# A change to a kernel

A Trainium2 kernel in raw Bass. Each change is traced through the code before it is run; then its result is given, and at the end why.

## The inputs

From the reference program:

~~~python
D_MODEL = 1024
BATCH = 1
SEQ = 1024
DEPTH = 1
DEC_BATCH = 8
DEC_SEQ = 8
PAST_LEN = 1024
PAGE_SIZE = 128
D_MIX = D_MODEL
HEAD_DIM = 64
H_GLA = (3 * D_MIX) // (8 * HEAD_DIM)
GLA_DK = HEAD_DIM // 2
GLA_DV = HEAD_DIM
GLA_LR = 16
GLA_GATE_NORM = 16.0
GLA_CHUNK = 64
GLA_W = H_GLA * GLA_DV
POOL_WIDTH = D_MIX // 4
POOL_WINDOWS = (2, 4, 8, 16)
POOL_GROUP = POOL_WIDTH // 4
POOL_HIST = 16 - 1
H_FOX = (3 * D_MIX) // (8 * HEAD_DIM)
FOX_W = H_FOX * HEAD_DIM
Q_BLOCK = 128
N_META = 16
EPS = 1e-6
SPLIT_SIZES = (H_GLA * GLA_DK, H_GLA * GLA_DK, GLA_W, GLA_LR, GLA_W,
               POOL_WIDTH, POOL_WIDTH,
               FOX_W, FOX_W, FOX_W, H_FOX, FOX_W)
D_IN = sum(SPLIT_SIZES)
SPLIT_IDX = tuple(sum(SPLIT_SIZES[:i + 1]) for i in range(len(SPLIT_SIZES) - 1))
kernel_name = "hymba_gla_pool_fox_step"
_drawn_inputs = setup_inputs
def setup_inputs(seed: int = 0) -> dict:
    key = jax.random.key(seed)
    ks = jax.random.split(key, 24)
    n_pages = PAST_LEN // PAGE_SIZE
    n_used = DEC_BATCH * n_pages
    n_phys = (n_used * 5) // 4
    nrm = jax.random.normal
    page_table = jax.random.permutation(ks[0], n_phys)[:n_used].reshape(DEC_BATCH, n_pages).astype(jnp.int32)
    fox_bias_base = jnp.linspace(1.0, 4.0, H_FOX)[None, :]
    return {
        "x_prompt": nrm(ks[1], (BATCH, SEQ, D_MODEL), jnp.float32),
        "x_sample": nrm(ks[2], (DEC_BATCH, DEC_SEQ, D_MODEL), jnp.float32),
        "cache_fox_k": nrm(ks[3], (DEPTH, n_phys, PAGE_SIZE, H_FOX, HEAD_DIM), jnp.float32),
        "cache_fox_v": nrm(ks[4], (DEPTH, n_phys, PAGE_SIZE, H_FOX, HEAD_DIM), jnp.float32),
        "cache_fox_logf": jax.nn.log_sigmoid(2.0 + 0.5 * nrm(ks[5], (DEPTH, n_phys, PAGE_SIZE, H_FOX), jnp.float32)),
        "state_gla": 0.5 * nrm(ks[6], (DEPTH, DEC_BATCH, H_GLA, GLA_DK, GLA_DV), jnp.float32),
        "state_pool": nrm(ks[7], (DEPTH, DEC_BATCH, POOL_HIST, POOL_WIDTH), jnp.float32),
        "page_table": page_table,
        "meta_tokens": nrm(ks[8], (N_META, D_MODEL), jnp.float32),
        "norm_pre": 1.0 + 0.05 * nrm(ks[9], (DEPTH, D_MODEL), jnp.float32),
        "norm_post": 1.0 + 0.05 * nrm(ks[10], (DEPTH, D_MODEL), jnp.float32),
        "w_in": nrm(ks[11], (DEPTH, D_MODEL, D_IN), jnp.float32) * D_MODEL ** -0.5,
        "gla_w_up": nrm(ks[12], (DEPTH, GLA_LR, H_GLA * GLA_DK), jnp.float32) * GLA_LR ** -0.5,
        "gla_b_gate": 0.1 * nrm(ks[13], (DEPTH, H_GLA * GLA_DK), jnp.float32),
        "gla_norm": 1.0 + 0.05 * nrm(ks[14], (DEPTH, GLA_DV), jnp.float32),
        "pool_w": nrm(ks[15], (DEPTH, 4, POOL_GROUP, POOL_GROUP), jnp.float32) * POOL_GROUP ** -0.5,
        "pool_scale": 1.0 + 0.1 * nrm(ks[16], (DEPTH, POOL_WIDTH), jnp.float32),
        "fox_b_f": fox_bias_base + 0.3 * nrm(ks[17], (DEPTH, H_FOX), jnp.float32),
        "w_out": nrm(ks[18], (DEPTH, D_MIX, D_MODEL), jnp.float32) * D_MIX ** -0.5,
    }
def setup_inputs(seed=0):
    import zlib
    import numpy as np
    out = dict(_drawn_inputs(seed))
    spreads = {}
    factors = {'cache_fox_logf': 3.956}
    for name, (base, spread) in spreads.items():
        noise = np.random.default_rng([zlib.crc32(name.encode()), seed]).standard_normal(out[name].shape)
        drawn = base * np.exp(spread * noise) if base else spread * noise
        out[name] = __import__('jax').numpy.asarray(drawn.astype(out[name].dtype))
    for name, factor in factors.items():
        out[name] = (out[name] * factor).astype(out[name].dtype)
    return out
~~~

## The kernel

This version passes the check below. Parts that the changes do not touch are left out, as marked.

~~~python
from contextlib import ExitStack
import concourse.bass as bass
from concourse import mybir
F32 = mybir.dt.float32
F32R = mybir.dt.float32r
BF16 = mybir.dt.bfloat16
I32 = mybir.dt.int32
ALU = mybir.AluOpType
ACT = mybir.ActivationFunctionType
AX = mybir.AxisListType
P = 128
D = 1024
KT = D // P
SEQ, NMETA = 1024, 16
NB, TS = 8, 8
LP = NMETA + SEQ
NS = NB * TS
NT = LP + NS
TH = NT // 3
NTILE = SEQ // P
# ... lines 21 to 23 left out
PAGE, NPAGE = 128, 8
PAST = PAGE * NPAGE
HIST = 15
CH = 64
# ... lines 28 to 42 left out
CHUNKS += [[(W_FV + P * i, 0, P)] for i in range(3)]
CHUNKS += [[(W_FG + P * i, 0, P)] for i in range(3)]
# ... lines 45 to 71 stand in the diff
    steps = []
    for b in range(NB):
        steps += [("R", ("page_kT", b, g)) for g in range(NPAGE)] + [("S", ("seq", b))]
        if b:
            steps += [("R", (k, b - 1)) for k in ("s_probsT_a", "s_probsT_b", "s_attend", "s_outT")]
# ... lines 77 to 79 left out
    order, given = [], 0
# ... lines 81 to 85 left out
    for n, (j, p) in enumerate(units):
        order += [("S", ("fox", j, 2 * p)), ("S", ("fox", j, 2 * p + 1))]
        mine = []
        if 1 <= n < last:
            upto = round(len(steps) * sum(weight[:n]) / sum(weight))
            mine, given = steps[given:upto], upto
# ... lines 92 to 110 left out
PROJ = [k[1] for k in SUSERS if k[0] == "proj"]
# ... lines 112 to 118 left out
def build(nc, a, o):
    with ExitStack() as ctx:
        def sb(name, shape, dt=F32):
            return ctx.enter_context(nc.sbuf_tensor(name, shape, dt))
        def sem(name):
            return ctx.enter_context(nc.semaphore(name))
        YF = sb("YF", [P, 14 * NT])
        Y = YF[:, 0:8 * NT].rearrange("p (s t) -> p s t", t=NT)
        QK = YF[:, 8 * NT:14 * NT].rearrange("p (s t) -> p s t", t=NT)
        xrows = YF[:, 0:9 * D].rearrange("p (t n) -> p t n", n=D)
        VR = sb("VR", [P, 10, 384])
        ident = sb("ident", [P, P])
# ... lines 131 to 147 left out
        eps = small[:, 13:14]
        one = small[:, 14:15]
        ssq = small[:, 15:24]
# ... lines 151 to 165 left out
        PS = ctx.enter_context(nc.psum_tensor("PS", [P, 8, 512], F32))
        def stage(*tensors):
            with ExitStack() as s:
                return [s.enter_context(nc.sbuf_tensor(n, d, t)) for n, d, t in tensors]
        region_a = ("RA", [P, 6 * NT], F32)
        RA, wr, wh, wl, xh, xl = stage(
# ... lines 172 to 202 left out
        kd_rows = Y[:, 5:7, :].rearrange("p s t -> p (s t)")[:, 0:9 * 192].rearrange("p (b n) -> p b n", n=192)
        kd_meta = QK[0:NMETA, 4, H * P:H * P + 192]
        kd_seq = Y[:, 5:7, :].rearrange("p s t -> p (s t)")[0:NS, 0:NB * 192].rearrange("p (b n) -> p b n", n=192)
        aT = YF[:, 5 * NT + 9 * 192:5 * NT + 9 * 192 + 2 * H * P].rearrange("p (a h t) -> p a h t", a=2, h=H)
        q_heads = [x.rearrange("p (h t) -> p h t", h=H) for x in (QK[:, 4, 0:H * P], q_odd[:, :])]
        gstate_s = QK[:, 5, 0:2 * NB * DV].rearrange("p (g b v) -> p g b v", g=2, b=NB)
# ... lines 209 to 214 stand in the diff
        s_rows = VR[0:96, 9, 0:P]
        nf_d = nc.dram_tensor("minus_F", [NB, H, PAST + TS], F32, kind="Internal").ap()
        d_x = [sem(f"d_x{t}") for t in range(9)]
        d_const, d_poolw = sem("d_const"), sem("d_poolw")
        d_w = [sem("d_w0"), sem("d_w1")]
        d_hist, d_idx, d_lf, d_ptab = sem("d_hist"), sem("d_idx"), sem("d_lf"), sem("d_ptab")
        d_nf, d_fl, d_s0 = sem("d_nf"), sem("d_fl"), sem("d_s0")
        d_out = sem("d_out")
        d_pool_out, d_state_out, d_k_out = sem("d_pool_out"), sem("d_state_out"), sem("d_k_out")
        d_k, d_v = [sem("d_k0"), sem("d_k1")], [sem("d_v0"), sem("d_v1")]
        d_bias = [sem("d_bias0"), sem("d_bias1")]
        d_wo = [sem("d_wo0"), sem("d_wo1")]
        d_post, d_xres, d_y = sem("d_post"), sem("d_xres"), sem("d_y")
        consts_set, pool_step = sem("consts_set"), sem("pool_step")
# ... lines 229 to 234 stand in the diff
        ring_full = sem("ring_full")
        ring_free = [sem("ring_free0"), sem("ring_free1")]
        s_full = sem("s_full")
        s_free = [sem("s_free0"), sem("s_free1")]
        act_step, dve_step = sem("act_step"), sem("dve_step")
        abs_done, ln_done, b_done, e_done, kd_sub, kd_exp = (
            sem("abs_done"), sem("ln_done"), sem("b_done"), sem("e_done"), sem("kd_sub"), sem("kd_exp"))
        zf_done, negF_done, page_scanned, fnew_done = sem("zf_done"), sem("negF_done"), sem("page_scanned"), sem("fnew_done")
        kb_moved = sem("kb_moved")
# ... lines 244 to 250 stand in the diff
        fmax_done = sem("fmax_done")
        wohi_done, wolo_done = sem("wohi_done"), sem("wolo_done")
        yhi_done, ylo_done = sem("yhi_done"), sem("ylo_done")
        zstat_done, z_done, y_done = sem("zstat_done"), sem("z_done"), sem("y_done")
# ... lines 255 to 269 left out
        def thirds(ap):
            return ap.rearrange("p (a t) -> p a t", t=TH)
        def chunk_stored(eng, c):
            eng.wait_ge(in_free[c % 2], c // 2 + 1)
# ... lines 274 to 279 left out
        def s_emptied(eng, user):
            eng.wait_ge(s_free[slot_of(user)], SN[user] + 1)
        def s_ready(eng, user):
            eng.wait_ge(s_full, SF[user] + 1)
# ... lines 284 to 287 left out
        def xcols(t):
            return [(0, P, NMETA + P * t)] if t < NTILE else [(0, NS, LP), (NS, NS + NMETA, 0)]
        def n_of(t):
# ... lines 291 to 298 stand in the diff
            src = ring_ready(eng, key)
            lo, hi = 3 * i, min(3 * i + 3, j + 2)
            full = min(hi, j + 1) - lo
            if full:
                ins = copy(probT[:, u % 2, lo:lo + full, :], src[:, 0:P * full].rearrange("p (b q) -> p b q", q=P))
# ... lines 304 to 309 stand in the diff
        wdst = wr[:, :, :, :]
        w_src = a["w_in"][0].rearrange("(k p) n -> p k n", p=P)
        W_COUNT = []
        for c in range(NCHUNK):
            W_COUNT.append((W_COUNT[c - 2] if c >= 2 else 0) + 16 * len(CHUNKS[c]))
        @block.sync
        def _(sp):
            def load_x(t):
                if t < NTILE:
                    sp.dma_start(xrows[:, t, :], a["x_prompt"][0, P * t:P * t + P, :]).then_inc(d_x[t], 16)
                else:
                    sp.dma_start(xrows[0:NS, t, :], a["x_sample"].rearrange("b t n -> (b t) n")).then_inc(d_x[t], 16)
                    sp.dma_start(xrows[NS:NS + NMETA, t, :], a["meta_tokens"]).then_inc(d_x[t], 16)
            def load_w(c):
                if c == 0:
                    sp.wait_ge(wz, 1)
                if c >= 2:
                    sp.wait_ge(whi_done, c - 1)
                    sp.wait_ge(wlo_done, c - 1)
                for col, at_, n in CHUNKS[c]:
# ... lines 330 to 336 stand in the diff
                    sp.wait_ge(xs_done, 9)
                    sp.wait_ge(xt_full, 9)
                    sp.dma_start(hist_rows, a["state_pool"][0].rearrange("b t c -> (b t) c")).then_inc(d_hist, 16)
                if c == 3:
                    drained(sp, ("logf_rows",))
                    sp.dma_start(o["logf_p"][0, 0, 0:P * NTILE, :].rearrange("(t p) h -> p t h", p=P),
                                 logf_t[:, 0:NTILE, :]).then_inc(d_out, 16)
                    sp.dma_start(o["logf_p"][0, 0, P * NTILE:LP, :], logf_t[0:NMETA, NTILE, :]).then_inc(d_out, 16)
                    sp.dma_start(o["logf_s"][0].rearrange("b t h -> (b t) h"),
                                 logf_t[NMETA:NMETA + NS, NTILE, :]).then_inc(d_out, 16)
# ... lines 347 to 370 left out
                if c == 12:
                    drained(sp, ("state", NCH))
# ... lines 373 to 389 stand in the diff
            def store_rows(which, src, t, done):
                dp, ds = (o["fox_" + which + x].rearrange("z b t h d -> (z b t) (h d)") for x in "ps")
                if t < NTILE:
                    sp.dma_start(dp[P * t:P * t + P], src[:, t, :]).then_inc(done, 16)
                else:
                    sp.dma_start(dp[P * t:LP], src[0:NMETA, t, :]).then_inc(done, 16)
                    sp.dma_start(ds, src[NMETA:NMETA + NS, t, :]).then_inc(done, 16)
# ... lines 397 to 454 left out
        def _(pool):
            g = pool
            n = [0]
            def link(ins):
                n[0] += 1
                ins.then_inc(pool_step, 1)
                g.wait_ge(pool_step, n[0])
# ... lines 462 to 504 left out
            g.memset(one[:, :], 1.0).then_inc(consts_set, 1)
# ... lines 506 to 508 left out
            def w_low(c):
                g.wait_ge(d_w[c % 2], W_COUNT[c])
                g.wait_ge(whi_done, c + 1)
                if c >= 2:
# ... lines 513 to 525 stand in the diff
            link(g.memset(reset[:, 0:1], 0.0))
            link(g.memset(reset[:, NMETA:LP].rearrange("p (c t) -> p c t", t=CH)[:, :, 0:1], 0.0))
            link(g.memset(reset[:, LP:NT].rearrange("p (c t) -> p c t", t=TS)[:, :, 0:1], 0.0))
            g.memset(ones_row, 1.0).then_inc(consts_set, 1)
# ... lines 530 to 536 left out
            g.wait_ge(in_full, NCHUNK)
# ... lines 538 to 540 left out
            g.wait_ge(d_ptab, 16)
# ... lines 542 to 549 stand in the diff
                    page = g.value_load(ptab[0:1, i:i + 1], min_val=0, max_val=a["cache_fox_v"].shape[1] - 1)
                    g.dma_start(pages[u][:, 1, i % NPAGE, :],
                                v_cache[bass.ds(page, 1)].rearrange("a p n -> (a p) n")).then_inc(d_v[u], 16)
                g.dma_start(v_new[:, u, :], VR[NMETA + TS * b:NMETA + TS * b + TS, NTILE, :]).then_inc(d_v[u], 16)
            for k in range(KT):
# ... lines 555 to 557 left out
            for n_, t in enumerate(PROJ):
                g.wait_ge(yhi_done, n_ + 1)
# ... lines 560 to 563 left out
        def _(act):
            n = [0]
            def link(ins):
                n[0] += 1
                ins.then_inc(act_step, 1)
                act.wait_ge(act_step, n[0])
            for dst, src in ((gpre[:, :], a["norm_pre"][0].rearrange("(k p) -> p k", p=P)),
# ... lines 571 to 575 left out
                             (bfox[:, :], a["fox_b_f"][0].rearrange("(p a) -> p a", a=1)),
# ... lines 577 to 599 stand in the diff
                for r0, r1, col in xcols(t):
                    ins = act.activation(xh[:, :, col:col + r1 - r0], xg[:, i % 3, :, r0:r1], ACT.Copy)
                ins.then_inc(xhi_done, 1)
            def w_high(c):
                if c >= NCHUNK:
                    return
                act.wait_ge(d_w[c % 2], W_COUNT[c])
# ... lines 607 to 616 stand in the diff
                if kind == "gate":
# ... lines 618 to 620 left out
                    act.activation(E[0:r, g, TH * t:TH * t + TH], src[0:r, 0:TH], ACT.Identity,
                                   bias=bgate[0:r, g:g + 1]).then_inc(freed(key), 1)
# ... lines 623 to 637 left out
                elif kind == "pool":
                    _, i, q = key
                    col, m = PIECES[q]
# ... lines 641 to 643 left out
                    act.activation(Y[:, 3 + i, col:col + m], src[:, 0:m], ACT.Copy,
                                   scale=pscale[:, i:i + 1]).then_inc(freed(key), 1)
# ... lines 646 to 665 left out
                elif kind == "meansq":
                    _, i, q = key
                    col, m = PIECES[q]
# ... lines 669 to 678 left out
            def store(c):
                src = chunk_psum(c)
                done = in_free[c % 2]
                if c == C_LF:
                    act.wait_ge(in_full, c + 1)
                    act.activation(thirds(glr), src[0:LR], ACT.Copy)
                    act.activation(thirds(logf), src[32:32 + H], ACT.Copy).then_inc(done, 1)
                elif C_PV <= c < C_PV + 2:
                    act.wait_ge(in_full, c + 1)
                    if c == C_PV:
                        act.wait_ge(b_done, 1)
                    else:
                        act.wait_ge(pool_done, 1)
                    act.activation(thirds(pv), src, ACT.Copy).then_inc(done, 1)
                elif c == C_QKB:
                    act.wait_ge(in_full, c + 1)
                    act.activation(thirds(QK[0:64, 4, :]), src[64:P], ACT.Copy).then_inc(kb_moved, 1)
                elif C_FK <= c < C_FK + 3:
                    act.wait_ge(in_full, c + 1)
                    act.activation(thirds(QK[:, c - C_FK, :]), src, ACT.Copy).then_inc(done, 1)
                elif C_FQ <= c < C_FQ + 3:
                    act.wait_ge(in_full, c + 1)
# ... lines 701 to 711 stand in the diff
                    if c == C_FV:
                        act.wait_ge(d_k_out, 16 * 10)
                    act.activation(thirds(E[:, c - C_FV, :]), src, ACT.Copy).then_inc(done, 1)
            def extra(c):
                if c == 1:
                    act.wait_ge(zf_done, 1)
                    for t in range(3):
                        drained(act, ("gate", 1, t))
                        drained(act, ("gate", 0, t))
                    parts = [(E[:, 0, :], E[:, 2, :]), (E[0:64, 1, :], E[0:64, 3, :]), (logf, ftmp)]
                    for z, t in parts:
                        act.activation(t, z, ACT.Abs).then_inc(abs_done, 1)
                    act.wait_ge(abs_done, 3)
                    for z, t in parts:
# ... lines 726 to 756 stand in the diff
                    act.wait_ge(smax_done, b + 1)
                    act.activation(sprob[:, b % 2, :], sprob[:, b % 2, :], ACT.Exp, bias=nmax[0:96, b % 2:b % 2 + 1],
                                   accum_out=rsum[0:96, b % 2:b % 2 + 1]).then_inc(sexp_done, 1)
                elif user[0] == "fox":
# ... lines 761 to 767 left out
                    act.activation(prob[:, u % 3, 0:m], s_slot(user)[:, 0:m], ACT.Exp,
                                   bias=nmax[:, 2 + u % 2:3 + u % 2],
                                   accum_out=rsum[:, 2 + u % 2:3 + u % 2]).then_inc(s_free[slot_of(user)], 1)
                else:
                    t = user[1]
                    n_ = PROJ.index(t)
# ... lines 774 to 824 left out
        def _(dve):
            n = [0]
            def link(ins):
                n[0] += 1
                ins.then_inc(dve_step, 1)
                dve.wait_ge(dve_step, n[0])
            def x_scale(i):
                t = XORDER[i]
                m = n_of(t)
                dve.wait_ge(rstd_done, i + 1)
                dve.tensor_scalar(xrows[0:m, t, :], xrows[0:m, t, :], ssq[0:m, t:t + 1], None, ALU.mult
# ... lines 836 to 857 stand in the diff
                    dve.wait_ge(ring_full, RI[("out", j - 2)] + 1)
                for g, r, n_ in ((0, P, 4), (1, 64, 2)):
                    ins = dve.tensor_tensor(q_heads[j % 2][0:r, 4 * g:4 * g + n_, 0:m],
                                            E[0:r, g, c0:c0 + m][:, None, :].to_broadcast([r, n_, m]),
                                            head_of[0:r, 0:n_, None].to_broadcast([r, n_, m]), ALU.mult)
# ... lines 863 to 919 left out
            def store(c):
                src = chunk_psum(c)
                done = in_free[c % 2]
                if C_GV <= c < C_GV + 3:
                    dve.wait_ge(in_full, c + 1)
                    dve.tensor_copy(thirds(Y[:, c - C_GV, :]), src).then_inc(done, 1)
                elif c == C_GKA:
                    dve.wait_ge(in_full, c + 1)
                    dve.wait_ge(kd_exp, 2)
                    dve.tensor_tensor(thirds(E[:, 2, :]), thirds(E[:, 2, :]), src, ALU.mult)
                    dve.tensor_tensor(thirds(E[:, 4, :]), thirds(E[:, 4, :]), src, ALU.mult).then_inc(done, 1)
                elif c == C_GQA:
                    dve.wait_ge(in_full, c + 1)
                    dve.scalar_tensor_tensor(out=thirds(E[:, 0, :]), in0=src, scalar=DK ** -0.5,
                                             in1=thirds(E[:, 0, :]), op0=ALU.mult, op1=ALU.mult).then_inc(done, 1)
                elif c == C_QKB:
                    dve.wait_ge(in_full, c + 1)
                    dve.wait_ge(kb_moved, 1)
                    kb = QK[0:64, 4, :]
                    dve.tensor_tensor(E[0:64, 3, :], E[0:64, 3, :], kb, ALU.mult)
# ... lines 940 to 960 stand in the diff
                    drained(dve, ("hist",))
                link(dve.tensor_copy(hx[i][:, :, HIST:HX], pv[:, LP:NT].rearrange("p (b t) -> p b t", t=TS)))
# ... lines 963 to 968 left out
                def add(dst, src, r, w):
# ... lines 970 to 974 left out
                every, low, high = slice(0, P), slice(0, 64), slice(64, P)
# ... lines 976 to 993 left out
            def extra(c):
# ... lines 995 to 997 left out
                if c == 1:
# ... lines 999 to 1006 left out
                    dve.wait_ge(consts_set, 2)
                    for g, r in ((0, P), (1, 64)):
# ... lines 1009 to 1013 left out
                        link(dve.tensor_copy(ebend[0:r, g, 17:25, None],
                                             b[:, LP:NT].rearrange("p (c t) -> p c t", t=TS)[:, :, TS - 1:TS]))
# ... lines 1016 to 1021 stand in the diff
                            b = E[0:r, 4 + g, s:e_].rearrange("p (c t) -> p c t", t=w)
# ... lines 1023 to 1028 stand in the diff
                                                  op1=ALU.subtract))
                    link(dve.tensor_copy(negF[32:32 + H, :], r1))
                    link(dve.tensor_copy(f, negF[32:32 + H, :]))
                    link(dve.tensor_tensor(r1, r1, f, ALU.subtract))
                    dve.tensor_copy(negF[64:64 + H, :], r1).then_inc(negF_done, 1)
                if c == 2:
                    dve.wait_ge(d_lf, 16)
                    for h in range(H):
                        dve.tensor_tensor_scan(page_F[:, h, :], ones_row[:, 0:PAGE], page_lf[:, :, h], 0.0,
                                               ALU.mult, ALU.add).then_inc(page_scanned, 1)
# ... lines 1039 to 1048 left out
                if c == C_PV + 1:
                    dve.wait_ge(d_fl, 16)
# ... lines 1051 to 1057 stand in the diff
                        dve.scalar_tensor_tensor(out=y, in0=y, scalar=gnorm[:, 0:1], in1=E[:, 3 + i, NMETA:NT],
# ... lines 1059 to 1071 stand in the diff
                    r = slice(64 * i, 64 * i + 64)
                    ins = dve.tensor_copy(q_diag[r, p_, :, TS * i:TS * i + TS],
                                          QK[r, 3 + p_, LP:NT].rearrange("p (b t) -> p b t", t=TS))
# ... lines 1075 to 1097 left out
            def finish(user):
# ... lines 1099 to 1112 left out
                else:
                    t = user[1]
                    n_ = PROJ.index(t)
# ... lines 1116 to 1126 left out
            for kind, key in PLAN:
# ... lines 1128 to 1159 left out
                elif key[0] == "s_outT":
                    src = ring_ready(dve, key)
                    c0 = LP + TS * key[1]
# ... lines 1163 to 1168 left out
                elif key[0] == "attend":
                    _, j, p_ = key
                    src = ring_ready(dve, key)
                    y = Y[:, 5 + p_, NMETA + P * j:NMETA + P * j + P]
                    dve.tensor_tensor(y, y, src[:, 0:P], ALU.mult).then_inc(freed(key), 1)
            for user in pending:
                finish(user)
        @block.tensor
# ... lines 1177 to 1192 stand in the diff
                    mh, ml = rhs_of(k)
                    pe.matmul(out, sh, mh, start=(k == 0), stop=False)
# ... lines 1195 to 1210 stand in the diff
                if kind == "gate":
                    _, g, t = key
                    if (g, t) == (0, 0):
                        chunk_stored(pe, C_LF)
# ... lines 1215 to 1225 left out
                elif kind == "v_rows":
                    b = key[1]
                    col, m = GBLOCKS[b]
# ... lines 1229 to 1243 left out
                elif kind == "pool":
                    _, i, q = key
                    col, m = PIECES[q]
# ... lines 1247 to 1249 left out
                elif kind == "kd_rows":
# ... lines 1251 to 1255 left out
                    for n_, b in enumerate((2 * i, 2 * i + 1)):
                        col, m = GBLOCKS[b]
# ... lines 1258 to 1260 left out
                elif kind == "state":
                    c = key[1]
                    b, r0, m = (9, 0, NMETA) if c == 0 else ((c - 1) // 2, CH * ((c - 1) % 2), CH)
# ... lines 1264 to 1274 left out
                elif kind == "scores":
                    j = key[1]
                    pe.wait_ge(qheads_done, j + 1)
                    for i in range(2):
                        c0 = NMETA + P * j + CH * i
# ... lines 1280 to 1303 left out
                elif kind == "sample_out":
                    drained(pe, ("sample_scores",))
                    pe.wait_ge(d_s0, 32)
                    for h in range(H):
                        rows, c0 = slice(64 * (h % 2), 64 * (h % 2) + 64), NS * (h // 2)
# ... lines 1309 to 1322 left out
                elif kind == "meansq":
                    _, i, q = key
                    col, m = PIECES[q]
                    pe.wait_ge(osq_done, i + 1)
                    ins = pe.matmul(out[:, 0:m], block_mean[:, :], E[:, i, col:col + m], start=True, stop=True)
                elif kind in ("k_rows", "fv_rows"):
# ... lines 1329 to 1331 left out
                    if t == 0:
                        chunk_stored(pe, last + 1)
                        chunk_stored(pe, last + 2)
                    m = P if t < NTILE else NMETA + NS
# ... lines 1336 to 1346 stand in the diff
                if g == 0:
                    pe.wait_ge(d_k[b % 2], 16 * NPAGE * (b // 2 + 1))
                for i in range(3):
                    ins = pe.transpose(out[:, P * i:P * i + P], pages[b % 2][:, 0, g, P * i:P * i + P], ident[:, :])
                ins.then_inc(ring_full, 1)
            def sample_scores(user):
# ... lines 1353 to 1367 left out
            def sample_probsT(key):
# ... lines 1369 to 1373 left out
                for g in range(4):
                    c0 = PAGE * (g0 + g)
# ... lines 1376 to 1379 left out
            def sample_attend(key):
# ... lines 1381 to 1386 left out
                for g in range(NPAGE + 1):
                    for p_ in range(3):
                        cols, qs = slice(P * p_, P * p_ + P), slice(16 * p_, 16 * p_ + 16)
# ... lines 1390 to 1400 left out
            def fox_scores(j, p_):
# ... lines 1402 to 1407 left out
                for c0 in range(0, m, 512):
                    c1 = min(c0 + 512, m)
# ... lines 1410 to 1412 left out
                for h, out, rows in heads:
                    for c0 in range(0, m, 512):
                        c1 = min(c0 + 512, m)
# ... lines 1416 to 1422 left out
            def project_out(user):
                t = user[1]
                n_ = PROJ.index(t)
# ... lines 1426 to 1431 left out
                for half in range(2):
                    cols = slice(512 * half, 512 * half + 512)
# ... lines 1434 to 1496 left out
~~~

## The check

Each version is built for the chip and then run in the instruction-level simulator with its race detector on. The run must end, and the outputs must be finite and agree with the reference within bounds. A version can fail by a data race, a semaphore race, a deadlock, NaN or inf, wrong values, a read of memory that it has not written, or a refusal by the build. The simulator fills memory that was never written with NaN and refuses most reads of bytes that still belong to an earlier tile.

## Change 1, to the kernel above

~~~diff
--- before.py
+++ after.py
@@ -45,27 +45,31 @@
 C_LF, C_GV, C_PV, C_GKA, C_GQA, C_QKB = 0, 1, 4, 6, 7, 8
 C_FK, C_FQ, C_GG, C_PG, C_FV, C_FG = 9, 12, 15, 18, 20, 23
 NCHUNK = len(CHUNKS)
+GATES = [*range(C_GG, C_PG + 2), *range(C_FG, NCHUNK)]
 GBLOCKS = [(NMETA + P * j, P) for j in range(NTILE)] + [(LP, NS), (0, NMETA)]
 PIECES = [(NMETA, SLOT), (NMETA + SLOT, SLOT), (NMETA + 2 * SLOT, NT - NMETA - 2 * SLOT)]
 def side_jobs():
     s = {c: [] for c in range(NCHUNK)}
     s[1] = [("gate", g, t) for g in range(2) for t in range(3)]
     s[3] = [("logf_rows",), ("page_prefix",)]
-    s[4] = [("v_rows", b) for b in range(10)] + [("hist",)]
-    s[5] = [("pool_last", 0)] + [("pool", 0, i) for i in range(3)]
-    s[6] = [("pool_last", 1)] + [("pool", 1, i) for i in range(3)]
-    s[9] = [("kd_rows", i) for i in range(5)] + [("state", 0)]
+    s[4] = [("v_rows", b) for b in range(10)] + [("hist",), ("pool_last", 0)]
+    s[5] = [("pool_last", 1)] + [("pool", 0, i) for i in range(3)]
+    s[6] = [("pool", 1, i) for i in range(3)]
+    s[8] = [("kd_rows", i) for i in range(5)] + [("state", 0)]
+    gla = []
+    for j in range(NTILE):
+        if j:
+            gla += [("out", j - 1)]
+        gla += [("scores", j), ("state", 2 * j + 1), ("state", 2 * j + 2)]
+    gla += [("sample_scores",), ("out", 7), ("sample_out",), ("sample_state", 0, 0), ("sample_state", 0, 1),
+            ("sample_state", 1, 0), ("sample_state", 1, 1)]
     for c in range(4):
-        for j in (2 * c, 2 * c + 1):
-            if j:
-                s[9 + c] += [("out", j - 1)]
-            s[9 + c] += [("scores", j), ("state", 2 * j + 1), ("state", 2 * j + 2)]
-    s[13] = [("out", 7), ("sample_scores",), ("sample_out",)]
-    s[13] += [("sample_state", g, i) for g in range(2) for i in range(2)]
-    s[14] = [("meansq", i, q) for i in range(3) for q in range(3)]
-    s[15] = [("k_rows", t) for t in range(9)]
-    s[23] = [("fv_rows", t) for t in range(9)]
+        s[9 + c] = gla[len(gla) * c // 4:len(gla) * (c + 1) // 4]
+    s[13] = [("meansq", i, q) for i in range(3) for q in range(3)]
+    s[14] = [("k_rows", t) for t in range(9)]
+    s[22] = [("fv_rows", t) for t in range(9)]
     return s
+FIRST_STEP = {4: 2, 5: 12, 6: 12}
 SIDE = side_jobs()
 def plan():
     units = [(j, p) for j in range(NTILE) for p in range(3)]
@@ -209,6 +213,7 @@
         k_out = RA[:, 0:9 * 384].rearrange("p (t n) -> p t n", n=384)
         gtmp = [E[:, 4, :], E[:, 5, :]]
         xg = RA[:, 0:3 * D].rearrange("p (a k t) -> p a k t", a=3, k=KT)
+        squares = RA[:, 3 * D:4 * D]
         at = 2 * NPAGE * 384
         sprobT = [sprobT0[:, :, :], RA[:, at:at + 9 * H * TS].rearrange("p (g q) -> p g q", q=H * TS)]
         v_new = q_odd[0:TS, :].rearrange("p (a n) -> p a n", a=2)
@@ -229,6 +234,7 @@
         wz = sem("wz")
         sq_done, rstd_done, xs_done = sem("sq_done"), sem("rstd_done"), sem("xs_done")
         xt_full, xg_done, xhi_done, xlo_done = sem("xt_full"), sem("xg_done"), sem("xhi_done"), sem("xlo_done")
+        xlo_dve = sem("xlo_dve")
         whi_done, wlo_done = sem("whi_done"), sem("wlo_done")
         in_full = sem("in_full")
         in_free = [sem("in_free0"), sem("in_free1")]
@@ -244,7 +250,7 @@
         qheads_done = sem("qheads_done")
         pool_done, kdseq_done, s0_scaled = sem("pool_done"), sem("kdseq_done"), sem("s0_scaled")
         osq_done, orstd_done, o_normed = sem("osq_done"), sem("orstd_done"), sem("o_normed")
-        gexp_done = sem("gexp_done")
+        gexp_done, gated = sem("gexp_done"), sem("gated")
         sbias_zero, fprob_done, srows_zero = sem("sbias_zero"), sem("fprob_done"), sem("srows_zero")
         qdiag_zero, qdiag_done = sem("qdiag_zero"), sem("qdiag_done")
         smax_done, sexp_done, sprob_done = sem("smax_done"), sem("sexp_done"), sem("sprob_done")
@@ -291,8 +297,6 @@
             return P if t < NTILE else NS + NMETA
         def ycol(t):
             return NMETA + P * t if t < NTILE else LP
-        def prev_gate(c):
-            return c - 2 if c != C_FG and c != C_FG + 1 else {C_FG: C_PG + 1, C_FG + 1: C_PG}[c]
         def probsT_drain(eng, key, copy):
             _, j, h, i = key
             u = UI[("fox", j, h)]
@@ -304,6 +308,12 @@
             if hi == j + 2:
                 ins = copy(probT[0:NMETA, u % 2, j + 1, :], src[0:NMETA, P * full:P * full + P])
             ins.then_inc(freed(key), 1)
+        def x_low(eng, i):
+            eng.wait_ge(xhi_done, i + 1)
+            for r0, r1, col in xcols(XORDER[i]):
+                ins = eng.tensor_tensor(xl[:, :, col:col + r1 - r0], xg[:, i % 3, :, r0:r1],
+                                        xh[:, :, col:col + r1 - r0].bitcast(F32), ALU.subtract)
+            return ins
         XORDER = [NTILE] + list(range(NTILE))
         GROUPS = [XORDER[0:3], XORDER[3:6], XORDER[6:9]]
         block = ctx.enter_context(nc.Block())
@@ -330,7 +340,8 @@
                     sp.dma_start(wr[:, c % 2, :, at_:at_ + n], w_src[:, :, col:col + n]).then_inc(d_w[c % 2], 16)
             for i, t in enumerate(XORDER):
                 load_x(t)
-            load_w(0)
+                if i == 3:
+                    load_w(0)
             load_w(1)
             def outputs(c):
                 if c == 1:
@@ -373,17 +384,17 @@
                     for g, n in ((0, 4), (1, 2)):
                         sp.dma_start(o["gla_p"][0, 0, 4 * g:4 * g + n].rearrange("h k v -> (h k) v"),
                                      gstate[0:DK * n, NCH % 3, g, :]).then_inc(d_out, 16)
-                if c == 13:
+                if c == 12:
                     drained(sp, ("sample_state", 1, 1))
                     drained(sp, ("sample_state", 1, 0))
                     for g, n in ((0, 4), (1, 2)):
                         sp.dma_start(o["gla_s"][0, :, 4 * g:4 * g + n].rearrange("b h k v -> (h k) b v"),
                                      gstate_s[0:DK * n, g]).then_inc(d_state_out, 16)
-                if c == 15:
+                if c == 14:
                     for t in range(9):
                         drained(sp, ("k_rows", t))
                         store_rows("k", k_out, t, d_k_out)
-                if c == 23:
+                if c == 22:
                     for t in range(9):
                         drained(sp, ("fv_rows", t))
                         store_rows("v", VR, t, d_out)
@@ -513,13 +524,9 @@
                     g.wait_ge(in_full, c - 1)
                 g.tensor_tensor(wl[:, c % 2], wr[:, c % 2], wh[:, c % 2].bitcast(F32), ALU.subtract
                                 ).then_inc(wlo_done, 1)
-            for i, t in enumerate(XORDER):
-                g.wait_ge(xhi_done, i + 1)
-                for r0, r1, col in xcols(t):
-                    ins = g.tensor_tensor(xl[:, :, col:col + r1 - r0], xg[:, i % 3, :, r0:r1],
-                                          xh[:, :, col:col + r1 - r0].bitcast(F32), ALU.subtract)
-                ins.then_inc(xlo_done, 1)
-                if i == 4:
+            for i in range(0, 9, 2):
+                x_low(g, i).then_inc(xlo_done, 1)
+                if i == 2:
                     w_low(0)
             g.wait_ge(xt_full, 9)
             link(g.memset(reset, 1.0))
@@ -542,8 +549,7 @@
             for b in range(NB):
                 u = b % 2
                 if b < 2:
-                    chunk_stored(g, NCHUNK - 1)
-                    chunk_stored(g, NCHUNK - 2)
+                    g.wait_ge(gated, len(GATES))
                 else:
                     drained(g, ("s_attend", b - 2))
                 for i in range(NPAGE * b, NPAGE * b + NPAGE):
@@ -577,23 +583,12 @@
                              (w_up[:, :], a["gla_w_up"][0])):
                 with nc.allow_non_contiguous_dma(reason="small vectors, one value per partition"):
                     act.dma_start(dst, src).then_inc(d_const, 16)
-            act.wait_ge(wz, 1)
-            act.wait_ge(consts_set, 1)
-            done = 0
-            for grp in GROUPS:
-                for t in grp:
-                    act.wait_ge(d_x[t], 16 if t < NTILE else 32)
-                    m = n_of(t)
-                    act.activation(xg[0:m, 0, :, :].rearrange("p k t -> p (k t)"), xrows[0:m, t, :], ACT.Square,
-                                   accum_out=ssq[0:m, t:t + 1]).then_inc(sq_done, 1)
-                    done += 1
-                    act.wait_ge(sq_done, done)
-                for t in grp:
-                    m = n_of(t)
-                    link(act.activation(ssq[0:m, t:t + 1], ssq[0:m, t:t + 1], ACT.Ln, bias=eps[0:m, :], scale=1.0 / D))
-                for t in grp:
-                    m = n_of(t)
-                    act.activation(ssq[0:m, t:t + 1], ssq[0:m, t:t + 1], ACT.Exp, scale=-0.5).then_inc(rstd_done, 1)
+            def x_squares(t):
+                act.wait_ge(d_x[t], 16 if t < NTILE else 32)
+                m = n_of(t)
+                act.activation(squares[0:m, :], xrows[0:m, t, :], ACT.Square,
+                               accum_out=ssq[0:m, t:t + 1]).then_inc(sq_done, 1)
+                act.wait_ge(sq_done, XORDER.index(t) + 1)
             def x_high(i):
                 t = XORDER[i]
                 act.wait_ge(xg_done, i + 1)
@@ -607,10 +602,22 @@
                 if c >= 2:
                     act.wait_ge(in_full, c - 1)
                 act.activation(wh[:, c % 2], wr[:, c % 2], ACT.Copy).then_inc(whi_done, 1)
-            for i in range(9):
+            act.wait_ge(wz, 1)
+            for n_, grp in enumerate(GROUPS):
+                for k, t in enumerate(grp):
+                    x_squares(t)
+                    if n_:
+                        x_high(3 * (n_ - 1) + k)
+                if n_ == 1:
+                    w_high(0)
+                for t in grp:
+                    m = n_of(t)
+                    link(act.activation(ssq[0:m, t:t + 1], ssq[0:m, t:t + 1], ACT.Ln, bias=eps[0:m, :], scale=1.0 / D))
+                for t in grp:
+                    m = n_of(t)
+                    act.activation(ssq[0:m, t:t + 1], ssq[0:m, t:t + 1], ACT.Exp, scale=-0.5).then_inc(rstd_done, 1)
+            for i in range(6, 9):
                 x_high(i)
-                if i == 2:
-                    w_high(0)
             w_high(1)
             def drain(key):
                 kind = key[0]
@@ -701,11 +708,11 @@
                     if c == C_FQ + 2:
                         act.wait_ge(d_state_out, 32)
                     act.activation(thirds(QK[:, 3 + c - C_FQ, :]), src, ACT.Copy, scale=HD ** -0.5).then_inc(done, 1)
-                elif C_GG <= c < C_PG + 2 or c >= C_FG:
+                elif c in GATES:
                     act.wait_ge(in_full, c + 1)
                     act.wait_ge(o_normed, 3)
                     if c >= C_GG + 2:
-                        chunk_stored(act, prev_gate(c))
+                        act.wait_ge(gated, GATES.index(c) - 1)
                     act.activation(thirds(gtmp[c % 2]), src, ACT.Exp, scale=-1.0).then_inc(gexp_done, 1)
                 elif C_FV <= c < C_FV + 3:
                     act.wait_ge(in_full, c + 1)
@@ -726,31 +733,33 @@
                         link(act.activation(t, t, ACT.Exp, scale=-1.0))
                     for (z, t), r in zip(parts, (P, 64, H)):
                         act.activation(t, t, ACT.Ln, bias=one[0:r, :]).then_inc(ln_done, 1)
+                if c == 2:
                     act.wait_ge(b_done, 1)
                     for g, r in ((0, P), (1, 64)):
                         act.activation(E[0:r, g, :], E[0:r, 4 + g, :], ACT.Exp, scale=GATE)
                         act.activation(E[0:r, 2 + g, :], E[0:r, 4 + g, :], ACT.Exp, scale=-GATE).then_inc(e_done, 1)
+                if c == 3:
                     act.wait_ge(kd_sub, 1)
                     for g, r in ((0, P), (1, 64)):
                         act.activation(E[0:r, 4 + g, :], E[0:r, 4 + g, :], ACT.Exp, scale=GATE)
                         act.activation(ebend[0:r, g, :], ebend[0:r, g, :], ACT.Exp, scale=GATE).then_inc(kd_exp, 1)
-                if c == 13:
+                if c == 12:
                     drained(act, ("sample_out",))
                     drained(act, ("out", 7))
                     for i in range(3):
                         act.activation(E[:, i, NMETA:NT], Y[:, i, NMETA:NT], ACT.Square).then_inc(osq_done, 1)
-                if c == 14:
+                if c == 13:
                     for q in range(3):
                         drained(act, ("meansq", 2, q))
                     for i in range(3):
                         act.activation(E[:, 3 + i, NMETA:NT], E[:, 3 + i, NMETA:NT], ACT.Exp,
                                        scale=-0.5).then_inc(orstd_done, 1)
             for c in range(1, NCHUNK + 1):
+                store(c - 1)
+                w_high(c + 1)
                 for key in SIDE[c - 1]:
                     drain(key)
                 extra(c - 1)
-                w_high(c + 1)
-                store(c - 1)
             def softmax_exp(user):
                 if user[0] == "seq":
                     b = user[1]
@@ -836,22 +845,26 @@
                                   ).then_inc(xs_done, 1)
             def x_pre(i):
                 m = n_of(XORDER[i])
-                u = 2 * i % 8
+                u = 4 + 2 * (i % 2)
                 dve.wait_ge(xt_full, i + 1)
                 if i >= 3:
-                    dve.wait_ge(xlo_done, i - 2)
-                else:
-                    dve.wait_ge(sq_done, 9)
+                    if i % 2:
+                        dve.wait_ge(xlo_done, (i - 3) // 2 + 1)
+                    else:
+                        dve.wait_ge(xlo_dve, (i - 4) // 2 + 1)
                 src = PS[:, u:u + 2, :].rearrange("p b (k t) -> p (b k) t", t=P)[:, :, 0:m]
                 dve.tensor_tensor(xg[:, i % 3, :, 0:m], src, gpre[:, :, None].to_broadcast([P, KT, m]), ALU.mult
                                   ).then_inc(xg_done, 1)
             dve.wait_ge(d_const, 16 * 8)
-            for i in range(2):
-                x_scale(i)
+            x_scale(0)
             for i in range(9):
-                if i + 2 < 9:
-                    x_scale(i + 2)
+                if i % 3 < 2:
+                    x_scale(i + 1)
                 x_pre(i)
+                if i % 3 == 2 and i + 1 < 9:
+                    x_scale(i + 1)
+                if i % 2 == 0 and i:
+                    x_low(dve, i - 1).then_inc(xlo_dve, 1)
             def split_heads(j):
                 c0, m = GBLOCKS[j]
                 if j >= 2:
@@ -940,21 +953,26 @@
                     dve.tensor_tensor(E[0:64, 5, :], E[0:64, 5, :], kb, ALU.mult)
                     dve.scalar_tensor_tensor(out=thirds(E[0:64, 1, :]), in0=src[0:64], scalar=DK ** -0.5,
                                              in1=thirds(E[0:64, 1, :]), op0=ALU.mult, op1=ALU.mult).then_inc(done, 1)
-                elif C_GG <= c < C_PG + 2 or c >= C_FG:
-                    gates = [x for x in range(NCHUNK) if C_GG <= x < C_PG + 2 or x >= C_FG]
+                elif c in GATES:
                     g = gtmp[c % 2]
-                    dve.wait_ge(gexp_done, gates.index(c) + 1)
-                    link(dve.tensor_scalar(g, g, 1.0, None, ALU.add))
-                    link(dve.reciprocal(g, g))
+                    dve.wait_ge(gexp_done, GATES.index(c) + 1)
                     if c < C_FG:
                         y = Y[:, c - C_GG, NMETA:NT]
-                        link(dve.tensor_tensor(thirds(g), src, thirds(g), ALU.mult))
                         if c >= C_PG:
                             drained(dve, ("pool", 1, 2))
                             drained(dve, ("pool", 1, 1))
-                        dve.tensor_tensor(y, y, g[:, NMETA:NT], ALU.mult).then_inc(done, 1)
+                        for t in range(3):
+                            c0, c1 = max(TH * t, NMETA), TH * t + TH
+                            yt = Y[:, c - C_GG, c0:c1]
+                            ins = dve.tensor_tensor(yt, yt, src[:, t, c0 - TH * t:], ALU.mult)
                     else:
-                        dve.tensor_tensor(thirds(Y[:, 5 + c - C_FG, :]), src, thirds(g), ALU.mult).then_inc(done, 1)
+                        y, g = Y[:, 5 + c - C_FG, :], g
+                        ins = dve.tensor_copy(thirds(y), src)
+                    ins.then_inc(done, 1)
+                    link(dve.tensor_scalar(g, g, 1.0, None, ALU.add))
+                    link(dve.reciprocal(g, g))
+                    chunk_stored(dve, c)
+                    dve.tensor_tensor(y, y, g if c >= C_FG else g[:, NMETA:NT], ALU.mult).then_inc(gated, 1)
             def pool_windows(i):
                 chunk_stored(dve, C_PV + i)
                 if i == 0:
@@ -1016,6 +1034,7 @@
                     dve.tensor_tensor_scan(f_sum[:, :], reset[0:H, LP:NT], logf[:, LP:NT], 0.0, ALU.mult, ALU.add
                                            ).then_inc(b_done, 1)
                     link(dve.tensor_tensor_scan(fcum[:, 0:LP], ones_row[0:H, :], logf[:, 0:LP], 0.0, ALU.mult, ALU.add))
+                if c == 2:
                     dve.wait_ge(e_done, 2)
                     for g, r in ((0, P), (1, 64)):
                         for s, e_, c0, c1, w in ((0, NMETA, 0, 1, NMETA), (NMETA, LP, 1, 17, CH), (LP, NT, 17, 25, TS)):
@@ -1023,6 +1042,7 @@
                             ins = dve.tensor_tensor(b, ebend[0:r, g, c0:c1, None].to_broadcast([r, c1 - c0, w]), b,
                                                     ALU.subtract)
                     ins.then_inc(kd_sub, 1)
+                if c == 3:
                     f, r1 = fcum[:, 0:LP], ftmp[:, 0:LP]
                     link(dve.tensor_scalar(negF[0:H, :], f, -1.0, None, ALU.mult))
                     link(dve.scalar_tensor_tensor(out=r1, in0=f, scalar=-1.0, in1=negF[0:H, :], op0=ALU.mult,
@@ -1051,7 +1071,7 @@
                     fs = f_sum[:, :].rearrange("h (b t) -> h b t", t=TS)
                     dve.tensor_tensor(fs, f_last[:, :, None].to_broadcast([H, NB, TS]), fs, ALU.subtract
                                       ).then_inc(fnew_done, 1)
-                if c == 14:
+                if c == 13:
                     dve.wait_ge(orstd_done, 3)
                     for i in range(3):
                         y = Y[:, i, NMETA:NT]
@@ -1059,13 +1079,11 @@
                                                  op0=ALU.mult, op1=ALU.mult).then_inc(o_normed, 1)
                     dve.wait_ge(o_normed, 3)
             for c in range(1, NCHUNK + 1):
+                store(c - 1)
                 for key in SIDE[c - 1]:
                     drain(key)
-                if c - 1 in (1, 14):
-                    extra(c - 1)
-                store(c - 1)
-                if c - 1 not in (1, 14):
-                    extra(c - 1)
+                extra(c - 1)
+            dve.wait_ge(gated, len(GATES))
             dve.wait_ge(qdiag_zero, 1)
             for p_ in range(3):
                 for i in range(2):
@@ -1177,16 +1195,6 @@
         def _(pe):
             pe.wait_ge(consts_set, 1)
             pe.wait_ge(d_const, 16 * 8)
-            for i, t in enumerate(XORDER):
-                u = 2 * i % 8
-                m = n_of(t)
-                pe.wait_ge(xs_done, i + 1)
-                if i >= 4:
-                    pe.wait_ge(xg_done, i - 3)
-                for k in range(KT):
-                    ins = pe.transpose(PS[:, u + k // 4, P * (k % 4):P * (k % 4) + m],
-                                       xrows[0:m, t, P * k:P * k + P], ident[0:m, 0:m])
-                ins.then_inc(xt_full, 1)
             def product(out, parts, rhs_of):
                 for k in range(KT):
                     sh, sl = parts(k)
@@ -1195,16 +1203,44 @@
                     pe.matmul(out, sh, ml, start=False, stop=False)
                     ins = pe.matmul(out, sl, mh, start=False, stop=(k == KT - 1))
                 return ins
+            def x_transposes(i):
+                t = XORDER[i]
+                u = 4 + 2 * (i % 2)
+                m = n_of(t)
+                pe.wait_ge(xs_done, i + 1)
+                if i >= 2:
+                    pe.wait_ge(xg_done, i - 1)
+                for k in range(KT):
+                    ins = pe.transpose(PS[:, u + k // 4, P * (k % 4):P * (k % 4) + m],
+                                       xrows[0:m, t, P * k:P * k + P], ident[0:m, 0:m])
+                ins.then_inc(xt_full, 1)
             def project_in(c):
                 pe.wait_ge(wlo_done, c + 1)
                 pe.wait_ge(whi_done, c + 1)
                 if c >= 2:
                     chunk_stored(pe, c - 2)
+                if c == 1:
+                    pe.wait_ge(xg_done, 9)
+                jobs = SIDE[c - 1] if c else []
+                steps, first, given = 3 * KT, FIRST_STEP.get(c - 1, 3), 0
                 for t in range(3):
+                    if c == 0:
+                        pe.wait_ge(xlo_done, (2, 4, 5)[t])
+                        pe.wait_ge(xlo_dve, (2, 3, 4)[t])
                     cols = slice(TH * t, TH * t + TH)
-                    ins = product(PS[:, 3 * (c % 2) + t, 0:TH], lambda k: (wh[:, c % 2, k, :], wl[:, c % 2, k, :]),
-                                  lambda k: (xh[:, k, cols], xl[:, k, cols]))
-                ins.then_inc(in_full, 1)
+                    out = PS[:, 3 * (c % 2) + t, 0:TH]
+                    for k in range(KT):
+                        high, low = wh[:, c % 2, k, :], wl[:, c % 2, k, :]
+                        pe.matmul(out, high, xh[:, k, cols], start=(k == 0), stop=False)
+                        pe.matmul(out, high, xl[:, k, cols], start=False, stop=False)
+                        ins = pe.matmul(out, low, xh[:, k, cols], start=False, stop=(k == KT - 1))
+                        if (t, k) == (2, KT - 1):
+                            ins.then_inc(in_full, 1)
+                        step = KT * t + k + 1
+                        upto = max(0, len(jobs) * (step - first) // (steps - first)) if step > first else 0
+                        for key in jobs[given:upto]:
+                            side(key)
+                        given = max(given, upto)
             def side(key):
                 kind = key[0]
                 out = ring_take(pe, key)
@@ -1336,11 +1372,10 @@
                     for i in range(3):
                         ins = pe.transpose(out[0:m, P * i:P * i + P], src[:, i, P * t:P * t + m], ident[:, :])
                 ins.then_inc(ring_full, 1)
-            pe.wait_ge(xlo_done, 9)
+            for i in range(9):
+                x_transposes(i)
             for c in range(NCHUNK):
                 project_in(c)
-                for key in SIDE[c]:
-                    side(key)
             def page_kT(key):
                 _, b, g = key
                 out = ring_take(pe, key)
~~~

### Trace

1. Hunks in order.
 - Constants: `GATES` added; `side_jobs` shifted about one chunk earlier and `gla` cut in quarters; `FIRST_STEP`.
 - Buffers: `squares = RA[:, 3D:4D]`. Semaphores: `xlo_dve`, `gated`. `prev_gate` removed, `x_low` shared.
 - SP: `load_w(0)` after four x loads; outputs keyed 12, 14, 22.
 - Pool: only even `x_low`; V pages wait on `gated`.
 - ACT: the `consts_set` wait goes, squares and highs interleave, gates wait on `gated`, extras split over 1, 2, 3, and store comes before drains.
 - DVE: x loop with odd lows, banks 4..7, new gate arithmetic, extras split.
 - PE: transposes in banks 4..7; side jobs inside `project_in`.

2. Space and shape. `RA` holds 6*1104 = 6624 columns and `squares` ends at 4096. It starts after `xg` (3072), so the junk squares no longer touch `xg`. That replaces `sq_done, 9`. Successive squares are separated by `act.wait_ge(sq_done, XORDER.index(t) + 1)`.

3. x pipeline, start. DVE: scale0; i=0 scale1, pre0; i=1 scale2, pre1; i=2 pre2, scale3, low1. ACT: squares 0..2, rstd 3, then square3, high0 (`xg_done` 1), high1, high2 (3), `w_high(0)`, rstd 6. pre2 precedes scale3 (rstd 4), so ACT gets `xg_done` 3 first: no cycle. Middle: i=5 runs pre5 and then scale6 (rstd 7); ACT's high5 needs `xg_done` 6, given by pre5. Last: scale8 at i=7, pre8, low7.

4. Reuse of `xg`. pre3 waits `xlo_done` 1 (low0), pre4 `xlo_dve` 1 (low1), pre5 `xlo_done` 2 (low2), pre6 `xlo_dve` 2 (low3, issued at i=4), pre7 `xlo_done` 3 (low4), pre8 `xlo_dve` 3 (low5, at i=6). Each names the tile three back. Pool runs low0, low2, then `w_low(0)`, which needs `w_high(0)`; ACT reaches that once `xg_done` is 3.

5. First projection by thirds. TH=368. Third 0 covers tiles 8, 0, 1, 2, so i=0..3: two even and two odd, matching (2,2). Third 1 ends at 735, inside tile 5 (i=6): evens 0,2,4,6 = 4, odds 1,3,5 = 3. Third 2 needs 5 and 4. All match. `E` is written only after `in_full`, which follows all lows.

6. Transpose banks. Tile i uses banks 4+2(i%2) and waits `xg_done` i-1, the reader of i-2. Chunk 0 writes banks 0..2. Chunk 1 writes 3..5 after `pe.wait_ge(xg_done, 9)`. Later side jobs on the PE queue follow that wait too.

7. Side jobs within open accumulations. The chunk groups occupy banks 3*(c%2)+t; the side outputs come from the ring, whose banks are not printed. The flag clear acts per bank, and the passing layout has six banks for chunks, leaving 6 and 7. At step 24 `upto` equals len(jobs), so all are issued. The last may follow `in_full`; consumers that need it must be ordered after it, for example by `drained`. Example: store(13) overwrites QK slot 4, read by `out`/`sample_out`; ACT's extra(12) has waited `drained(act, ("sample_out",))` and `("out", 7)` earlier in its queue.

8. Store before drain. ACT store(5) overwrites `pv`, read by `pool_last` 0. That job now sits in SIDE[4]. ACT and DVE drain SIDE[4] before their next extras, and store(5) waits `pool_done` 1. `pool_windows(0)` must come no later than DVE's extra(4) to serve pool 0, so either drain engine leaves an order. Whether both pool groups share a window buffer stands in lines left out; `hx[i]` is per group.

9. Split extras. ACT extra(2) waits `b_done`, DVE extra(2) waits `e_done` 2, ACT extra(3) waits `kd_sub`, store(6) waits `kd_exp` 2 at iteration 7. No cycle. negF moves to extra(3); its readers' lines are omitted.

10. Does ACT read `eps` unordered, the `consts_set` wait being gone? `wz` is still awaited. The memset that raises it is in omitted lines; if it is the `eps` memset or follows it on Pool, the order holds. Undecided on the print.

11. Gate arithmetic. src is [P,3,368]; third 0 uses columns 16..367, 352 on both sides. PSUM is one input only. `in_free` rises after the last src read; `chunk_stored(dve, c)` plus links order the final multiply. FG copies src into Y then multiplies: same product.

12. Gate buffers. GATES = 15..19, 23, 24, 25. c=17 waits `gated` 1, 18 waits 2, 19 waits 3. c=23 has index 5 and waits `gated` 4, that is, chunks 15..18. It writes `gtmp[1]`, last used by chunk 19 (19%2=1), which needs 5. Does another path cover it? ACT awaits `in_full` 24, and project_in(23) issues 9*20//21 = 8 `fv_rows` jobs before that increment, each needing the slot of the job two back drained. If DVE drains any among the first ones, its increment comes after chunk 19's last multiply on its strict FIFO queue. The drain split is omitted. A hint: `k_out` reaches column 3456, into E[:,3] (from 3312), which DVE's o_norm reads. ACT draining those rows alone would have had no printed wait against it, which suggests that DVE takes part in row drains. c=24 waits 5 (needs 18's, 4) and c=25 waits 6 (chunk 23): both covered.

13. Pages. V pages fill RA 3072..6144, over `gtmp` (4416 up), and Pool waits `gated` 8. K pages fill 0..3072, clear of `gtmp`. DVE waits `gated` 8 before the decode part.

14. SP order. outputs(12) waits for sample_state issued inside project_in(13), which needs weights 13. The loop interleaving loads and outputs is omitted; with loads two ahead it holds. sample_scores now precedes out 7, but uses `q_heads[0]` while out 7 uses `q_heads[1]`.

15. Weighing. No certain fault is reached. The riskiest access is ACT's write of `gtmp[1]` at chunk 23, one count short, closed only by `in_full` through the `fv_rows` drains if DVE does some. Next are `eps` behind `wz` and the SP loop. The careful counts elsewhere favour a pass; if it fails, a data race is likeliest.

Verdict before the run: it passes the check (chance of passing: 66 in 100).

### Result

The version failed with a data race.

~~~text
RaceCondition: Single-core race (core 0)
WRITE(RA) without proper synchronization with prior op READ(RA) which is DVE instruction #206, but this WRITE is only synchronized with DVE instructions through #203.
Prior Instruction I-3611 : DVE TensorTensor wait:S[in_free1]>=10 out=[dt.float32@YF_set+4432:[[15456, 128], [1, 1088]]] in=[dt.float32@YF_set+4432:[[15456, 128], [1, 1088]], dt.float32@RA_set+5536:[[6624, 128], [1, 1088]]] op=AluOpType.mult  update:S[gated]++1
Current Instruction I-2808 : ACT Activation wait:S[gated]>=4 out=[dt.float32@RA_set+5520:[[6624, 128], [1, 1104]]] in=[dt.float32@PS_set+1536:[[4096, 128], [512, 3], [1, 368]], 0, -1, 0] func=ActivationFunctionType.Exp  update:S[gexp_done]++1
~~~

## Trying a fix

Step 12 found this: ACT's Exp of chunk 23 (`gated` >= 4, RA+5520) overwrites `gtmp[1]` without being ordered after DVE #206, chunk 19's multiply (`in_free1` >= 10), which reads it; the wait covers DVE only through #203. The count must name the last gate of equal parity: 5.

~~~diff
--- before.py
+++ after.py
@@ -713,5 +713,5 @@
                     act.wait_ge(o_normed, 3)
                     if c >= C_GG + 2:
-                        act.wait_ge(gated, GATES.index(c) - 1)
+                        act.wait_ge(gated, max(i + 1 for i, x in enumerate(GATES) if x < c and x % 2 == c % 2))
                     act.activation(thirds(gtmp[c % 2]), src, ACT.Exp, scale=-1.0).then_inc(gexp_done, 1)
                 elif C_FV <= c < C_FV + 3:
~~~

The counts become 1, 2, 3, 5, 4, 6 for chunks 17, 18, 19, 23, 24, 25, so each follows the last reader of its `gtmp` slot. Chunk 19's increment needs nothing from ACT after its own Exp, so waiting for 5 cannot close a cycle. Chunk 24's 4 is already implied. The remaining risk is a later fault hidden by this one, in the last gates or the decode part, whose waits are largely left out. Chance of passing: 85 in 100.

The patched version passed the check.

The run confirms that the raised wait ends the race; the version was not run on a chip. The try credits the wait with too much: a count of 4 in `gated` reaches only chunk 18's multiply. The order through #203 fits the other path, on which ACT waits for `in_full` 24 and PE had waited for chunk 19's `in_free` increment. The patch cures the fault. Chunk 23's Exp can no longer overlap chunk 19's closing arithmetic, an overlap that sharing `gtmp[1]` never allowed, and the rest of the change stays. The choice of the scratch by `c % 2`, made in both ACT and DVE, is the other place to mend.

## Why change 1 failed

The scratch alternates by chunk number, while the wait counted places in `GATES`. The two rules agree only while neighbours in the list alternate in parity, and the list jumps from 19 to 23, both odd. Before the change, `prev_gate` mapped `C_FG` to `C_PG + 1`, and `in_free` rose at the last multiply. Now it rises before it.

The Trainium skill's architecture page says that engines run in parallel and that unsynced access to the same memory is a real hazard. A chip has no order here either. Whether the long gap in time would hide it was not run.

The trace in hindsight. Step 12 found the place and the missing count, then let a guess close it: "If DVE drains any among the first ones". The hint offered, that `k_out` overlaps `E[:,3]`, concerns `k_rows` at most and says nothing about who drains `fv_rows`. The message shows that no such path ordered the two accesses.

The printed diff pointed to the fault. The removed `prev_gate` treated chunks 23 and 24 as special. The printed waits offered nothing in its place: PE's `chunk_stored` wait on chunk 19 meets `in_free`, which now rises before the last multiply. Step 15 named this access as the riskiest, yet forecast a pass. The counts in steps 4, 5 and 12 hold on recount.

To carry over. When a wait moves from "the previous user of this buffer" to a running count, tabulate buffer, last user and count for every user, above all where the list of users skips numbers. A count found one short can be taken as closed only once the wait that orders the two accesses by another path has been found.
